# Rescheduling of the layer-0 S5 setup on the vector engine (rotation tables, B matrices) and of the stick-breaking diagonal step across the filler slots

A Trainium2 kernel in raw Bass, reviewed for correctness before it was run.

## The reference

~~~python
import math
import jax
import jax.numpy as jnp
from jax import lax
import numpy as np
D_MODEL = 1024
BATCH = 1
SEQ = 256
DEPTH = 2
HEAD_DIM = 64
RMS_EPS = 1e-6
ROPE_THETA = 10000.0
Q_BLOCK = 128
N_BRANCHES = 3
BRANCH_WIDTH = 512
SSM_WIDTH = BRANCH_WIDTH
SSM_GROUP = 16
SSM_GROUPS = SSM_WIDTH // SSM_GROUP
SSM_STATE = 64
DT_MIN = 0.001
DT_MAX = 0.1
NSA_HEADS = 8
NSA_KV_HEADS = 2
NSA_GROUP = NSA_HEADS // NSA_KV_HEADS
NSA_WIDTH = NSA_HEADS * HEAD_DIM
NSA_KV_COLS = 3 * 2 * NSA_KV_HEADS * HEAD_DIM
NSA_GATE_COLS = 3 * NSA_HEADS
CMP_LEN = 32
CMP_STRIDE = 16
CMP_HIDDEN = 128
SEL_LEN = 64
SEL_TOPK = 16
WINDOW = 512
FORCE_BONUS = 1e6
SB_HEADS = 8
SB_WIDTH = SB_HEADS * HEAD_DIM
D_FF = 2816
CONV_WIDTH = 3
IN_WIDTH = SSM_WIDTH + NSA_WIDTH + NSA_KV_COLS + NSA_GATE_COLS + 3 * SB_WIDTH + N_BRANCHES * D_MODEL
kernel_name = "hybrid_s5_nsa_stickbreak_gated_merge"
def rms_norm(x, g):
    xf = x.astype(jnp.float32)
    y = xf * lax.rsqrt(jnp.mean(xf * xf, axis=-1, keepdims=True) + RMS_EPS)
    return (y * g.astype(jnp.float32)).astype(x.dtype)
def rope_tables(seq_len):
    inv_freq = 1.0 / (ROPE_THETA ** (jnp.arange(0, HEAD_DIM, 2, dtype=jnp.float32) / HEAD_DIM))
    ang = jnp.arange(seq_len, dtype=jnp.float32)[:, None] * inv_freq[None, :]
    return jnp.cos(ang), jnp.sin(ang)
def apply_rope(t, cos, sin):
    t1, t2 = jnp.split(t.astype(jnp.float32), 2, axis=-1)
    c = cos[None, :, None, :]
    s = sin[None, :, None, :]
    return jnp.concatenate([t1 * c - t2 * s, t1 * s + t2 * c], axis=-1).astype(t.dtype)
def split_columns(proj):
    sizes = (SSM_WIDTH, NSA_WIDTH, NSA_KV_COLS, NSA_GATE_COLS, 3 * SB_WIDTH, N_BRANCHES * D_MODEL)
    points = [int(p) for p in np.cumsum(sizes)[:-1]]
    return jnp.split(proj, points, axis=-1)
def masked_softmax(s, mask):
    s = jnp.where(mask, s, -jnp.inf)
    m = jnp.max(s, axis=-1, keepdims=True)
    m = jnp.where(jnp.isfinite(m), m, 0.0)
    e = jnp.exp(s - m)
    return e / jnp.maximum(jnp.sum(e, axis=-1, keepdims=True), 1e-30)
def s5_mixer(u, lam_re, lam_im, log_step, b_re, b_im, c_re, c_im, d_skip, w_glu):
    bsz, seq, _ = u.shape
    f32 = jnp.float32
    ug = u.reshape(bsz, seq, SSM_GROUPS, SSM_GROUP).astype(f32)
    step = jnp.exp(log_step.astype(f32))[:, None]
    lr = lam_re.astype(f32)
    li = lam_im.astype(f32)
    mag = jnp.exp(lr * step)
    a_re = mag * jnp.cos(li * step)
    a_im = mag * jnp.sin(li * step)
    den = lr * lr + li * li
    nr = a_re - 1.0
    f_re = (nr * lr + a_im * li) / den
    f_im = (a_im * lr - nr * li) / den
    br = b_re.astype(f32)
    bi = b_im.astype(f32)
    bb_re = f_re[..., None] * br - f_im[..., None] * bi
    bb_im = f_re[..., None] * bi + f_im[..., None] * br
    x_re = jnp.einsum('bsgi,gpi->bsgp', ug, bb_re)
    x_im = jnp.einsum('bsgi,gpi->bsgp', ug, bb_im)
    a_re_b = jnp.broadcast_to(a_re, x_re.shape)
    a_im_b = jnp.broadcast_to(a_im, x_re.shape)
    def combine(e1, e2):
        a1r, a1i, b1r, b1i = e1
        a2r, a2i, b2r, b2i = e2
        return (a2r * a1r - a2i * a1i,
                a2r * a1i + a2i * a1r,
                a2r * b1r - a2i * b1i + b2r,
                a2r * b1i + a2i * b1r + b2i)
    _, _, h_re, h_im = lax.associative_scan(combine, (a_re_b, a_im_b, x_re, x_im), axis=1)
    y = (jnp.einsum('gip,bsgp->bsgi', c_re.astype(f32), h_re)
         - jnp.einsum('gip,bsgp->bsgi', c_im.astype(f32), h_im)
         + d_skip.astype(f32) * ug)
    y = jax.nn.gelu(y.reshape(bsz, seq, SSM_WIDTH))
    y = y * jax.nn.sigmoid(y @ w_glu.astype(f32))
    return y.astype(u.dtype)
def compress_blocks(t, w1, w2, pos):
    seq = t.shape[1]
    n_cmp = (seq - CMP_LEN) // CMP_STRIDE + 1
    idx = jnp.arange(n_cmp)[:, None] * CMP_STRIDE + jnp.arange(CMP_LEN)[None, :]
    blocks = t[:, idx] + pos[None, None, :, None, :]
    hid = jax.nn.gelu(jnp.einsum('bnlhd,lde->bnhe', blocks, w1))
    return jnp.einsum('bnhe,ed->bnhd', hid, w2)
def selected_attention(qg, k, v, sel_idx):
    bsz, seq, n_kv, n_grp, hd = qg.shape
    n_sel = seq // SEL_LEN
    n_top = sel_idx.shape[-1]
    scale = HEAD_DIM ** -0.5
    kb = k.reshape(bsz, n_sel, SEL_LEN, n_kv, hd).transpose(0, 3, 1, 2, 4)
    vb = v.reshape(bsz, n_sel, SEL_LEN, n_kv, hd).transpose(0, 3, 1, 2, 4)
    gather = jax.vmap(jax.vmap(lambda blocks, ix: blocks[ix]))
    offs = jnp.arange(SEL_LEN)
    n_keys = n_top * SEL_LEN
    def block(i):
        t0 = i * Q_BLOCK
        qi = lax.dynamic_slice_in_dim(qg, t0, Q_BLOCK, axis=1)
        ix = lax.dynamic_slice_in_dim(sel_idx, t0, Q_BLOCK, axis=2)
        kg = gather(kb, ix).reshape(bsz, n_kv, Q_BLOCK, n_keys, hd)
        vg = gather(vb, ix).reshape(bsz, n_kv, Q_BLOCK, n_keys, hd)
        kpos = (ix[..., None] * SEL_LEN + offs).reshape(bsz, n_kv, 1, Q_BLOCK, n_keys)
        tq = (t0 + jnp.arange(Q_BLOCK))[:, None]
        s = jnp.einsum('bqhgd,bhqmd->bhgqm', qi, kg).astype(jnp.float32) * scale
        p = masked_softmax(s, kpos <= tq)
        return jnp.einsum('bhgqm,bhqmd->bqhgd', p, vg.astype(jnp.float32))
    out = lax.map(block, jnp.arange(seq // Q_BLOCK))
    return jnp.moveaxis(out, 0, 1).reshape(bsz, seq, n_kv, n_grp, hd)
def window_attention(qg, k, v):
    bsz, seq, n_kv, n_grp, hd = qg.shape
    scale = HEAD_DIM ** -0.5
    span = WINDOW + Q_BLOCK
    kp = jnp.pad(k, ((0, 0), (WINDOW, 0), (0, 0), (0, 0)))
    vp = jnp.pad(v, ((0, 0), (WINDOW, 0), (0, 0), (0, 0)))
    def block(i):
        t0 = i * Q_BLOCK
        qi = lax.dynamic_slice_in_dim(qg, t0, Q_BLOCK, axis=1)
        ki = lax.dynamic_slice_in_dim(kp, t0, span, axis=1)
        vi = lax.dynamic_slice_in_dim(vp, t0, span, axis=1)
        kpos = t0 - WINDOW + jnp.arange(span)
        tq = t0 + jnp.arange(Q_BLOCK)
        diff = tq[:, None] - kpos[None, :]
        mask = (diff >= 0) & (diff < WINDOW) & (kpos[None, :] >= 0)
        s = jnp.einsum('bqhgd,bkhd->bhgqk', qi, ki).astype(jnp.float32) * scale
        p = masked_softmax(s, mask)
        return jnp.einsum('bhgqk,bkhd->bqhgd', p, vi.astype(jnp.float32))
    out = lax.map(block, jnp.arange(seq // Q_BLOCK))
    return jnp.moveaxis(out, 0, 1).reshape(bsz, seq, n_kv, n_grp, hd)
def nsa_mixer(q, k_all, v_all, gates, w1_k, w2_k, pos_k, w1_v, w2_v, pos_v):
    bsz, seq = q.shape[:2]
    f32 = jnp.float32
    scale = HEAD_DIM ** -0.5
    qg = q.reshape(bsz, seq, NSA_KV_HEADS, NSA_GROUP, HEAD_DIM)
    t_pos = jnp.arange(seq)
    kc = compress_blocks(k_all[:, :, 0], w1_k, w2_k, pos_k)
    vc = compress_blocks(v_all[:, :, 0], w1_v, w2_v, pos_v)
    n_cmp = kc.shape[1]
    cmp_start = jnp.arange(n_cmp) * CMP_STRIDE
    s_cmp = jnp.einsum('bthgd,bnhd->bhgtn', qg, kc).astype(f32) * scale
    p_cmp = masked_softmax(s_cmp, (cmp_start + CMP_LEN - 1)[None, :] <= t_pos[:, None])
    o_cmp = jnp.einsum('bhgtn,bnhd->bthgd', p_cmp, vc.astype(f32))
    n_sel = seq // SEL_LEN
    sel_start = jnp.arange(n_sel) * SEL_LEN
    overlap = ((cmp_start[:, None] < sel_start[None, :] + SEL_LEN)
               & (cmp_start[:, None] + CMP_LEN > sel_start[None, :])).astype(f32)
    p_sel = jnp.einsum('bhgtn,nj->bhtj', p_cmp, overlap)
    blk = jnp.arange(n_sel)[None, :]
    t_blk = (t_pos // SEL_LEN)[:, None]
    valid = blk <= t_blk
    forced = (blk == 0) | (blk == t_blk) | (blk == t_blk - 1)
    rank = jnp.where(valid, p_sel + FORCE_BONUS * forced.astype(f32), -FORCE_BONUS)
    _, sel_idx = lax.top_k(rank, min(SEL_TOPK, n_sel))
    o_slc = selected_attention(qg, k_all[:, :, 1], v_all[:, :, 1], sel_idx)
    o_win = window_attention(qg, k_all[:, :, 2], v_all[:, :, 2])
    g = gates.astype(f32)
    o = g[..., 0:1] * o_cmp + g[..., 1:2] * o_slc + g[..., 2:3] * o_win
    return o.reshape(bsz, seq, NSA_WIDTH).astype(q.dtype)
def stick_breaking_attention(q, k, v):
    bsz, seq, n_h, hd = q.shape
    scale = HEAD_DIM ** -0.5
    kpos = jnp.arange(seq)
    vf = v.astype(jnp.float32)
    def block(i):
        t0 = i * Q_BLOCK
        qi = lax.dynamic_slice_in_dim(q, t0, Q_BLOCK, axis=1)
        z = jnp.einsum('bqhd,bkhd->bhqk', qi, k).astype(jnp.float32) * scale
        tq = t0 + jnp.arange(Q_BLOCK)
        causal = kpos[None, :] < tq[:, None]
        log_rest = jnp.where(causal, jax.nn.log_sigmoid(-z), 0.0)
        after = lax.cumsum(log_rest, axis=3, reverse=True) - log_rest
        w = jnp.where(causal, jnp.exp(jax.nn.log_sigmoid(z) + after), 0.0)
        return jnp.einsum('bhqk,bkhd->bqhd', w, vf)
    out = lax.map(block, jnp.arange(seq // Q_BLOCK))
    return jnp.moveaxis(out, 0, 1).reshape(bsz, seq, n_h, hd).astype(q.dtype)
def conv_ffn(h, w_up, conv_w, conv_b, w_down):
    u = h @ w_up
    c = lax.conv_general_dilated(
        u, conv_w[:, None, :], window_strides=(1,), padding=((CONV_WIDTH - 1, 0),),
        dimension_numbers=('NWC', 'WIO', 'NWC'), feature_group_count=u.shape[-1]) + conv_b
    gate, val = jnp.split(c, 2, axis=-1)
    return (jax.nn.silu(gate) * val) @ w_down
def setup_inputs(seed: int = 0) -> dict:
    key = jax.random.key(seed)
    ks = iter(jax.random.split(key, 32))
    f32 = jnp.float32
    L = DEPTH
    G, P, I = SSM_GROUPS, SSM_STATE, SSM_GROUP
    def nrm(shape, scale):
        return jax.random.normal(next(ks), shape, f32) * scale
    return {
        'x': nrm((BATCH, SEQ, D_MODEL), 1.0),
        'norm_mix': 1.0 + nrm((L, D_MODEL), 0.02),
        'w_in': nrm((L, D_MODEL, IN_WIDTH), D_MODEL ** -0.5),
        'ssm_lam_re': -0.5 + nrm((L, G, P), 0.01),
        'ssm_lam_im': jnp.pi * jnp.arange(P, dtype=f32) + nrm((L, G, P), 0.01),
        'ssm_log_step': jax.random.uniform(next(ks), (L, G), f32, math.log(DT_MIN), math.log(DT_MAX)),
        'ssm_b_re': nrm((L, G, P, I), (2 * I) ** -0.5),
        'ssm_b_im': nrm((L, G, P, I), (2 * I) ** -0.5),
        'ssm_c_re': nrm((L, G, I, P), (2 * P) ** -0.5),
        'ssm_c_im': nrm((L, G, I, P), (2 * P) ** -0.5),
        'ssm_d': nrm((L, G, I), 1.0),
        'ssm_w_glu': nrm((L, SSM_WIDTH, SSM_WIDTH), SSM_WIDTH ** -0.5),
        'cmp_w1_k': nrm((L, CMP_LEN, HEAD_DIM, CMP_HIDDEN), (CMP_LEN * HEAD_DIM) ** -0.5),
        'cmp_w2_k': nrm((L, CMP_HIDDEN, HEAD_DIM), CMP_HIDDEN ** -0.5),
        'cmp_pos_k': nrm((L, CMP_LEN, HEAD_DIM), 0.1),
        'cmp_w1_v': nrm((L, CMP_LEN, HEAD_DIM, CMP_HIDDEN), (CMP_LEN * HEAD_DIM) ** -0.5),
        'cmp_w2_v': nrm((L, CMP_HIDDEN, HEAD_DIM), CMP_HIDDEN ** -0.5),
        'cmp_pos_v': nrm((L, CMP_LEN, HEAD_DIM), 0.1),
        'w_branch': nrm((L, N_BRANCHES, BRANCH_WIDTH, D_MODEL), BRANCH_WIDTH ** -0.5),
        'w_out': nrm((L, D_MODEL, D_MODEL), D_MODEL ** -0.5),
        'norm_ffn': 1.0 + nrm((L, D_MODEL), 0.02),
        'ffn_w_up': nrm((L, D_MODEL, 2 * D_FF), D_MODEL ** -0.5),
        'ffn_conv_w': nrm((L, CONV_WIDTH, 2 * D_FF), CONV_WIDTH ** -0.5),
        'ffn_conv_b': nrm((L, 2 * D_FF), 0.02),
        'ffn_w_down': nrm((L, D_FF, D_MODEL), D_FF ** -0.5),
        'norm_final': 1.0 + nrm((D_MODEL,), 0.02),
    }
def reference(x, norm_mix, w_in, ssm_lam_re, ssm_lam_im, ssm_log_step, ssm_b_re, ssm_b_im,
              ssm_c_re, ssm_c_im, ssm_d, ssm_w_glu, cmp_w1_k, cmp_w2_k, cmp_pos_k,
              cmp_w1_v, cmp_w2_v, cmp_pos_v, w_branch, w_out, norm_ffn, ffn_w_up,
              ffn_conv_w, ffn_conv_b, ffn_w_down, norm_final):
    bsz, seq, _ = x.shape
    cos, sin = rope_tables(seq)
    for l in range(DEPTH):
        h = rms_norm(x, norm_mix[l])
        proj = h @ w_in[l]
        u_ssm, q_nsa, kv_nsa, g_nsa, qkv_sb, g_merge = split_columns(proj)
        o_ssm = s5_mixer(u_ssm, ssm_lam_re[l], ssm_lam_im[l], ssm_log_step[l], ssm_b_re[l],
                         ssm_b_im[l], ssm_c_re[l], ssm_c_im[l], ssm_d[l], ssm_w_glu[l])
        q_b = apply_rope(q_nsa.reshape(bsz, seq, NSA_HEADS, HEAD_DIM), cos, sin)
        kv = kv_nsa.reshape(bsz, seq, 3, 2, NSA_KV_HEADS, HEAD_DIM)
        k_b = apply_rope(kv[:, :, :, 0].reshape(bsz, seq, 3 * NSA_KV_HEADS, HEAD_DIM), cos, sin)
        k_b = k_b.reshape(bsz, seq, 3, NSA_KV_HEADS, HEAD_DIM)
        v_b = kv[:, :, :, 1]
        gates_b = jax.nn.sigmoid(g_nsa).reshape(bsz, seq, NSA_KV_HEADS, NSA_GROUP, 3)
        o_nsa = nsa_mixer(q_b, k_b, v_b, gates_b, cmp_w1_k[l], cmp_w2_k[l], cmp_pos_k[l],
                          cmp_w1_v[l], cmp_w2_v[l], cmp_pos_v[l])
        qkv = qkv_sb.reshape(bsz, seq, 3, SB_HEADS, HEAD_DIM)
        o_sb = stick_breaking_attention(qkv[:, :, 0], qkv[:, :, 1], qkv[:, :, 2]).reshape(bsz, seq, SB_WIDTH)
        branches = jnp.stack([o_ssm, o_nsa, o_sb], axis=2).astype(x.dtype)
        y = jnp.einsum('bsnc,ncd->bsnd', branches, w_branch[l])
        gate = jax.nn.sigmoid(g_merge.reshape(bsz, seq, N_BRANCHES, D_MODEL))
        x = x + (jnp.sum(gate * y, axis=2) @ w_out[l]).astype(x.dtype)
        h = rms_norm(x, norm_ffn[l])
        x = x + conv_ffn(h, ffn_w_up[l], ffn_conv_w[l], ffn_conv_b[l], ffn_w_down[l]).astype(x.dtype)
    return rms_norm(x, norm_final)
_drawn_inputs = setup_inputs
def setup_inputs(seed=0):
    import zlib
    import numpy as np
    out = dict(_drawn_inputs(seed))
    spreads = {}
    factors = {'norm_mix': 3.654,
     'ssm_lam_re': 64.0,
     'ssm_lam_im': 21.269,
     'ssm_log_step': 134.728,
     'ssm_b_re': 37.744,
     'ssm_b_im': 38.024,
     'ssm_c_re': 200.0,
     'ssm_c_im': 200.0,
     'cmp_pos_k': 8.0,
     'cmp_pos_v': 2.757,
     'norm_ffn': 2.922,
     'ffn_conv_b': 2.879,
     'norm_final': 21.88}
    for name, (base, spread) in spreads.items():
        noise = np.random.default_rng([zlib.crc32(name.encode()), seed]).standard_normal(out[name].shape)
        drawn = base * np.exp(spread * noise) if base else spread * noise
        out[name] = jnp.asarray(drawn.astype(out[name].dtype))
    for name, factor in factors.items():
        out[name] = (out[name] * factor).astype(out[name].dtype)
    return out
~~~

## The kernel before

This version passed the check below.

Parts that the change does not touch are left out, as marked.

~~~python
from contextlib import ExitStack
import concourse.bass as bass
from concourse import mybir
F32 = mybir.dt.float32
F32R = mybir.dt.float32r
ALU = mybir.AluOpType
ACT = mybir.ActivationFunctionType
AX = mybir.AxisListType.X
P = 128
D = 1024
T = 256
DEPTH = 2
KD = D // P
NT = T // P
EPS = 1e-6
HD = 64
SCALE = HD ** -0.5
HEADS = 8
CH = 512
JC = CH // P
GROUPS, STATES, GCH = 32, 64, 16
ST = GROUPS * STATES // P
CMP, CSTR = 32, 16
NC = (T - CMP) // CSTR + 1
L2 = CMP // 2
F = 2816
FT = F // P
STEPS = F // (2 * P)
NEG = -1e30
TWO_PI = 6.283185307179586
PI_HIGH = 6.28125
PI_MID = int((TWO_PI - PI_HIGH) * 2 ** 21) / 2 ** 21
PI_PARTS = (PI_HIGH, PI_MID, TWO_PI - PI_HIGH - PI_MID)
MAGIC = 1.5 * 2 ** 23
C_U, C_Q, C_KV = 0, 512, 1024
C_G = 1792
C_SQ, C_SK, C_SV = 1816, 2328, 2840
C_M = 3352
RING = 3
SLOT = 2048
VG = 2 * P + 3 * HEADS
PLAN = ([("vg", k) for k in range(2)]
        + [("pair", C_KV, C_KV + 256), ("pair", C_KV + 512, C_KV + 128)]
        + [("heads", C_Q + P * i, C_Q + CH // 2 + P * i) for i in range(2)]
        + [("in", c + 256 * i) for c in (C_U, C_SQ, C_SK) for i in range(2)]
        + [("wide", C_SV, k) for k in range(2)]
        + [("wide", C_M + D * b + CH * h, k) for b in (1, 2, 0) for h in range(2) for k in range(2)]
        + [("branch", b, h) for b in (1, 2, 0) for h in range(2)]
        + [("out", CH * h, k) for h in range(2) for k in range(2)])
C_FFN = len(PLAN)
CHUNKS = C_FFN + 3 * STEPS
assert CHUNKS % RING == 0
SIDES = [2, 2, 1, 1, 1, 1]
I_U, I_FILL = 6, 8
I_Y = I_FILL + 18
I_OUT = I_Y + 6
LOOP = 4
assert 3 + 2 * LOOP == STEPS
PIECE = SLOT // 2
SPLIT = 3
BY_ROW = ({i for i, p in enumerate(PLAN) if p[0] in ("vg", "wide", "branch", "out")}
          | {C_FFN + 4 + 3 * c for c in range(STEPS - 1)} | {CHUNKS - 1})
PIECES = [(i, e) for i in range(CHUNKS) for e in range(2)]
PIECE_OF = {at: s for s, at in reversed(list(enumerate(PIECES)))}
S_U, S_FILL, S_Y, S_OUT, S_FFN = (PIECE_OF[(i, 0)] for i in (I_U, I_FILL, I_Y, I_OUT, C_FFN))
S_K, S_Q = 4, 8
assert len(PIECES) % SPLIT == 0 and S_Y == S_FILL + 36 and S_OUT == S_Y + 12
TURN = 12
FILL = ([("sbq", 0), ("sbq", 1), ("sbk", 0), ("sbk", 1), ("sbv", 0), ("sbv", 1)]
        + [("gate", b, i) for b in (1, 2, 0) for i in range(4)]
        + [("y", 1, i) for i in range(4)] + [("glu", 0), ("glu", 1)] + [("y", 2, i) for i in range(4)])
U_VG, U_K, U_Q, U_U, U_FILL = 0, 2, 4, 6, 8
U_GLU = U_FILL + 22
U_Y = U_FILL + len(FILL)
U_OUT = U_Y + 4
U_FFN = U_OUT + 4
UNITS = U_FFN + 2 * STEPS
assert UNITS % 2 == 0
def ffn_piece(c, n=0):
    return S_FFN + 2 * n + (4 + 6 * (c - 1) if c else 0)
SLOTS = 2 * len(FILL)
NSA = 16
CMP_HID, CMP_OUT, CMP_S, CMP_T = 0, 2, 3, 6
PAIRS = NSA // 2
ROUNDS = [m for m in range(PAIRS) for _ in range(1 + m % 2)]
NSA_S = {5 + (5 * m) // 2: m for m in range(PAIRS)}
NSA_X = {s + 1: m for s, m in NSA_S.items()}
NSA_R = {s + 2: m for s, m in NSA_S.items()}
NSA_T = {s + 3 + e: 3 * (m // 2) + m % 2 + e for s, m in NSA_S.items() for e in range(1 + m % 2)}
NSA_C = {s + 1: r for s, r in NSA_T.items()}
NSA_V = {s + (4 if 0 < m and m % 2 == 0 else 5): m for s, m in NSA_S.items()}
SB_Z = {s: k for k, s in enumerate((25, 29, 34, 39))}
SB_A = {s + 1: k for s, k in SB_Z.items()}
SB_P = {s + 2: k for s, k in SB_Z.items()}
SB_R = {s + 3 + (k == 2): k for s, k in SB_Z.items()}
SB_M = {s + 1: k for s, k in SB_R.items()}
SB_O = {s + 2: k for s, k in SB_R.items()}
SB_D = {s - (k == 0): k for s, k in SB_M.items()}
S5_X = {4 + (7 * p + 1) // 2: p for p in range(ST // 2)}
S5_T = {s + 1: p for s, p in S5_X.items()}
S5_G = {s + 2 + e: 2 * p + e for s, p in S5_X.items() for e in range(2)}
S5_Y = {s + 5 + (p == 5): p // 2 for s, p in S5_X.items() if p % 2}
TABLE = {0: (4, 10, 5, 6), 1: (4, 10, 6, 7), 2: (10, ST, 5, 6), 3: (10, ST, 6, 7)}
OS_SPLIT = {47: 0, 49: 1}
GELU, ON_SPLIT, OB_SPLIT = 42, 34, 46
SPLIT_AT = {q: S_FILL + 2 + q for q in range(1, 37)} | {(32 if j < 7 else 36) + 2 * j: S_Y + j for j in range(3, 10)}
K_ID, K_ROT, K_TRI, K_NEG1 = 0, 128, 256, 384
K_COS, K_SIN = 512, 768
K_MASK = 1024
K_CMASK = 1280
K_PAR = 1312
K_NPAR = 1314
K_HALF = 1316
K_SUM = 1318
K_ALL = 1350
A_D, A_PK, A_PV, A_PKS = 16, 64, 80, 112
L_RE, L_IM, L_ST = 0, 32, 64
B_W0, B_W1, B_PVS = 0, 22 * 2, 96
C_W2, C_B = 0, 44
def constants():
    import numpy as np
    k = np.zeros((P, K_ALL), np.float32)
    i = np.arange(P)
    k[:, K_ID:K_ID + P] = np.eye(P)
    for m in range(P):
        d = m % HD
        if d < HD // 2:
            k[m + HD // 2, K_ROT + m] = -1.0
        else:
            k[m - HD // 2, K_ROT + m] = 1.0
    k[:, K_TRI:K_TRI + P] = -(i[:, None] >= i[None, :]).astype(np.float32)
    k[:, K_NEG1:K_NEG1 + P] = -1.0
    freq = (np.float32(1.0) / (np.float32(10000.0) ** (np.arange(0, HD, 2, dtype=np.float32) / np.float32(HD))))
    ang = np.arange(T, dtype=np.float32)[:, None] * freq[None, :].astype(np.float32)
    cs, sn = np.cos(ang).T, np.sin(ang).T
    k[:, K_COS:K_COS + T] = np.tile(cs, (4, 1))
    k[:, K_SIN:K_SIN + T] = np.tile(sn, (4, 1))
    k[:, K_MASK + P:K_MASK + 2 * P] = np.where(i[None, :] <= i[:, None], 0.0, NEG)
    for t in range(NT):
        ends = np.arange(NC) * CSTR + CMP - 1
        k[:, K_CMASK + 16 * t:K_CMASK + 16 * t + NC] = np.where(ends[None, :] <= i[:, None] + P * t, 0.0, NEG)
    for w in range(2):
        k[:, K_PAR + w] = ((i // GCH) % 2 == w)
        k[:, K_NPAR + w] = -k[:, K_PAR + w]
        k[:, K_HALF + w] = (i // STATES == w)
    k[i, K_SUM + i % 32] = 1.0
    return k
def kind_of(i):
    return PLAN[i][0] if i < C_FFN else "ffn"
class Tally:
    def __init__(self, sem, name, per_round, start=0, rounds=DEPTH):
        self.sem, self.name, self.per_round, self.start, self.made = sem, name, per_round, start, 0
        self.total = per_round * rounds
    def up(self, n=1):
        self.made += n
        return n
    def last(self):
        return self.start + self.made
    def at(self, r, k):
        return r * self.per_round + (self.start + k)
def build(nc, x, norm_mix, w_in, ssm_lam_re, ssm_lam_im, ssm_log_step, ssm_b_re, ssm_b_im,
          ssm_c_re, ssm_c_im, ssm_d, ssm_w_glu, cmp_w1_k, cmp_w2_k, cmp_pos_k,
          cmp_w1_v, cmp_w2_v, cmp_pos_v, w_branch, w_out, norm_ffn, ffn_w_up,
          ffn_conv_w, ffn_conv_b, ffn_w_down, norm_final, consts, out):
    with ExitStack() as ctx:
        def sb(name, shape, dtype=F32):
            return ctx.enter_context(nc.sbuf_tensor(name, shape, dtype))
        def bank(name):
            return ctx.enter_context(nc.psum_tensor(name, [P, 512], F32))
        tallies = []
        def sem(name, per_round=0, start=0, rounds=DEPTH):
            t = Tally(ctx.enter_context(nc.semaphore(name)), name, per_round, start, rounds)
            tallies.append(t)
# ... lines 174 to 219 left out
        BL = sb("BL", [P, 2, JC, P])
        CL = sb("CL", [P, 2, JC, P])
# ... lines 222 to 245 left out
        CN = cnat[:, :, :, :].rearrange("p c j q -> p (c j q)").rearrange("p (j q) -> p j q", j=JC)
        bx = gate[:, 0:4, :].rearrange("p a b -> p (a b)").rearrange("p (c t i) -> p c t i", c=2, t=ST)
        cx = gate[:, 4:8, :].rearrange("p a b -> p (a b)").rearrange("p (c j q) -> p c j q", c=2, j=JC)
        tmp_d = [gate[:, 8 + 4 * c:12 + 4 * c, :].rearrange("p a b -> p (a b)").rearrange("p (t n) -> p t n", t=ST)
                 for c in range(2)]
        tmp_p = [s5h[:, 2 * c:2 * c + 2].rearrange("p a b t -> p (a b t)").rearrange("p (t n) -> p t n", t=ST)
# ... lines 252 to 596 left out
        def _(pe):
# ... lines 598 to 605 left out
            def piece(l, s, o, turn=0):
                pe.wait_ge(w_lo.sem, w_lo.at(l, s + 1) + turn)
                hi, lo = (w[:, s % SPLIT, :].rearrange("p (k n) -> p k n", k=KD) for w in (wh, wl))
                for k in range(KD):
                    if s == S_FFN and k % JC == 0:
                        pe.wait_ge(h_ready.sem, h_ready.at(l, 11 + k // JC))
                    mm(o, hi[:, k, :], hh[:, k, :], k == 0, False)
# ... lines 613 to 615 left out
            def across(l, s, t, o, first, n, start, stop):
                hi, lo = (w[:, s % SPLIT, 0:2 * n].rearrange("p (k n) -> p k n", k=2) for w in (wh, wl))
                c = slice(P * t, P * t + P)
                for k in range(2):
                    mm(o, hl[:, first + k, c], hi[:, k, :], start and k == 0, False)
                    mm(o, hh[:, first + k, c], lo[:, k, :], False, False)
                    ins = mm(o, hh[:, first + k, c], hi[:, k, :], False, stop and k == 1)
                return ins
            def wide(l, s, r, n, first, at=None):
                pe.wait_ge(w_lo.sem, w_lo.at(l, s + 1))
                for t in range(NT):
# ... lines 627 to 630 left out
                    ins = across(l, s, t, pj[t][:, :], first, CH, r == 0, r == 3)
                    if r == 3 and t == 0:
                        ins.then_inc(wide_done.sem, wide_done.up())
                ins.then_inc(w_used.sem, w_used.up())
# ... lines 635 to 661 left out
            for l in range(DEPTH):
# ... lines 663 to 714 left out
                def filler(q):
# ... lines 716 to 730 left out
                    elif kind == "y":
                        b, i = at
                        r = 2 * (i % 2) + odd
                        e, t = r // 2, r % 2
                        if i < 2 and t == 0:
                            pe.wait_ge(b_split.sem, b_split.at(l, 1 + e if b == 1 else 3))
                        branch_rows(l, S_Y + 4 * (b - 1) + 2 * (i // 2) + e, e, t, n - n % 2, 4 * (b - 1))
# ... lines 738 to 827 left out
                def nsa_values(m):
# ... lines 829 to 834 left out
                    for b in range(2):
                        for k in range(t + 1):
                            for s in range(2):
                                src = pT[:, s, P * (2 * b + k):P * (2 * b + k) + P] if t else \
                                    pT[:, 0, P * (2 * s + b):P * (2 * s + b) + P]
                                ins = mm(outs[s], vn[:, k, b, HD * s:HD * s + HD], src, False, b == 1 and k == t)
                    ins.then_inc(v_done.sem, v_done.up())
                    in_y["o"] += t
# ... lines 843 to 943 left out
                for h in range(2):
                    for r in range(4 - 2 * h):
                        first = 2 * r + JC if r < 2 else 2 * r - JC
                        wide(l, S_OUT + 4 * h + r, r, U_OUT + 2 * h, first,
                             [5 + 2 * (r // 2) + t for t in range(NT)] if h == 0 else None)
                        if h == 0 and r < 2:
                            turn_merged(l, r, 1)
                for t in range(NT):
# ... lines 952 to 976 left out
                def dn(s, c, turn=0, times=1):
                    pe.wait_ge(a_split.sem, a_split.at(l, c + 1) + turn * 2)
                    for k in range(2):
                        pe.wait_ge(w_lo.sem, w_lo.at(l, s + k + 1) + turn * TURN)
                        for t in range(NT):
                            for h in range(2):
                                ins = down(s, k, t, h, times == 1 and c == 0 and k == 0, False)
                        ins.then_inc(w_used.sem, 1)
                        w_used.made += times
# ... lines 986 to 1000 left out
                for t in range(NT):
                    for k in range(2):
                        if t == 0 and k:
                            pe.wait_ge(w_lo.sem, w_lo.at(l, s + 2))
                        for h in range(2):
                            ins = down(s, k, t, h, False, k == 1)
                            if k:
                                ins.then_inc(down_done.sem, down_done.up())
                        if t and k == 0:
                            ins.then_inc(w_used.sem, w_used.up())
                pe.wait_ge(down_done.sem, down_done.at(l, 4))
                pe.sem_inc(w_used.sem, w_used.up())
        @block.scalar
        def _(a):
            A = nc.scalar.activation
# ... lines 1016 to 1037 left out
            def split_hi(l, s, turn=0, times=1):
                i = PIECES[s][0]
                a.wait_ge(landed[i % RING].sem, chunk_at(l, i) + turn * 32)
                if kind_of(i) == "branch" and i < I_Y + 2:
                    a.wait_ge(upper_in[i - I_Y].sem, upper_in[i - I_Y].at(l, 16))
                if i < len(SIDES):
# ... lines 1044 to 1049 left out
            for l in range(DEPTH):
# ... lines 1051 to 1106 left out
                for q in range(SLOTS):
                    f = q // 2
                    if q in SPLIT_AT:
                        split_hi(l, SPLIT_AT[q])
                    if q - 1 in NSA_V and NSA_V[q - 1] % 2:
                        m = NSA_V[q - 1]
                        a.wait_ge(v_done.sem, v_done.at(l, m + 1))
# ... lines 1114 to 1132 left out
                    if q in NSA_R:
# ... lines 1134 to 1141 left out
                        ins.then_inc(s_prob.sem, s_prob.up())
                    if q in SB_M:
                        k = SB_M[q]
                        a.wait_ge(r_done.sem, r_done.at(l, k + 1))
                        for e in range(2):
# ... lines 1147 to 1303 left out
        def _(v):
            TT, TS, STT = nc.vector.tensor_tensor, nc.vector.tensor_scalar, nc.vector.scalar_tensor_tensor
# ... lines 1306 to 1384 left out
            def turns():
# ... lines 1386 to 1407 left out
                v.wait_ge(turns_ready.sem, 1)
            def table(tmp, lo, hi, first, last):
                m = hi - lo
                tc, tn = tab[:, 0, lo:hi, :], tab[:, 1, lo:hi, :]
                for e in range(first, last):
# ... lines 1413 to 1415 left out
                    nn = tn[:, :, n - 1:n].broadcast_to([P, m, n])
                    TT(tc[:, :, n:2 * n], tc[:, :, 0:n], cn, ALU.mult)
                    TT(u, tn[:, :, 0:n], nn, ALU.mult)
                    TT(tn[:, :, n:2 * n], tn[:, :, 0:n], cn, ALU.mult)
                    stepped(TT(w, tc[:, :, 0:n], nn, ALU.mult))
                    TT(tc[:, :, n:2 * n], tc[:, :, n:2 * n], u, ALU.subtract)
                    stepped(TT(tn[:, :, n:2 * n], tn[:, :, n:2 * n], w, ALU.add))
            def s5_b():
                v.wait_ge(mats_in.sem, mats_in.at(0, 16 * 6))
                f, g = w3(tiles_of(fr, 0)), w3(tiles_of(fi, 0))
                TT(bb[:, 0], bnat[:, 0], f, ALU.mult)
                TT(bbt[:, 0], bnat[:, 1], g, ALU.mult)
                TT(bb[:, 1], bnat[:, 1], f, ALU.mult)
                stepped(TT(bbt[:, 1], bnat[:, 0], g, ALU.mult))
                TT(bb[:, 0], bb[:, 0], bbt[:, 0], ALU.subtract)
                stepped(TT(bb[:, 1], bb[:, 1], bbt[:, 1], ALU.add))
                v.wait_ge(bx_clear.sem, 1)
                for c in range(2):
                    nc.vector.tensor_copy(bx[0:STATES, c, :, 0:GCH], bb[0:STATES, c])
                    nc.vector.tensor_copy(bx[STATES:P, c, :, GCH:2 * GCH], bb[STATES:P, c])\
                        .then_inc(bx_ready.sem, bx_ready.up())
            for l in range(DEPTH):
                n = 2 * l
                if l:
                    split_lo(l, 0)
                    x_down(l - 1, 0, 0)
                    x_down(l - 1, 0, 1)
                norm_bias(n, 0)
                if l == 0:
                    v.wait_ge(lam_in.sem, 64)
                    for w in range(DEPTH):
                        rows = slice(L_ST + 32 * w, L_ST + 32 * w + ST)
                        nc.vector.tensor_copy(
                            stP[rows, :].rearrange("t (w p) -> t w p", w=2),
                            lstep[rows, :].rearrange("t (w o) -> t w o", o=1).broadcast_to([ST, 2, HD]))\
                            .then_inc(step_row.sem, 1)
                norm_rows(n, 0)
                if l:
                    x_down(l - 1, 1, 0)
                    turned_lo(l, 1, 0, 0, 0)
                    x_down(l - 1, 1, 1)
                    turned_lo(l, 2, 0, 1, JC)
                    split_lo(l, 1)
                    split_lo(l, 2)
                norm_bias(n, 1)
                norm_rows(n, 1)
                if l == 0:
                    turned_lo(l, 1, 0, 0, 0)
                    turned_lo(l, 2, 0, 1, JC)
                    split_lo(l, 0)
                turned_lo(l, 3, 1, 0, 0)
                turned_lo(l, 4, 1, 1, JC)
                if l == 0:
                    split_lo(l, 1)
                    split_lo(l, 2)
                    angles()
                for s in range(3, 5):
                    split_lo(l, s)
                if l == 0:
                    turns()
                split_lo(l, 5)
                if l == 0:
                    table(tmp_d, 0, ST, 0, 3)
                split_lo(l, 6)
                if l == 0:
                    table(tmp_d, 0, ST, 3, 4)
                split_lo(l, 7)
                if l == 0:
                    table(tmp_d, 0, ST, 4, 5)
                split_lo(l, 8)
                if l == 0:
                    table(tmp_d, 0, 4, 5, 6)
                split_lo(l, 9)
                if l == 0:
                    table(tmp_d, 0, 4, 6, 7)
                split_lo(l, 10)
                if l == 0:
                    s5_b()
                for s in range(11, 13):
                    split_lo(l, s)
                split_lo(l, 13)
                sin_b = kon[:, K_SIN:K_SIN + T].rearrange("p (o t) -> p o t", o=1)
                for n, (o, dst) in enumerate(((bO, kr[:, 0:2, :]), (bX[1], kr[:, 2:3, :]),
                                              (bA, qr[:, 0:2, :]), (bB, qr[:, 2:4, :]))):
                    v.wait_ge(rot_done.sem, rot_done.at(l, n + 1))
                    if n:
                        v.wait_ge(rot_ready.sem, rot_ready.at(l, n))
                    m = dst.shape[1]
                    r2 = rt[:, 0:T * m].rearrange("p (m t) -> p m t", m=m)
                    TT(r2, o[:, 0:T * m].rearrange("p (m t) -> p m t", m=m), sin_b.broadcast_to([P, m, T]), ALU.mult)\
                        .then_inc(dve_step.sem, dve_step.up())
                    v.wait_ge(dve_step.sem, dve_step.last())
                    v.wait_ge(rot_cos.sem, rot_cos.at(l, n + 1))
                    TT(dst, dst, r2, ALU.add).then_inc(rot_ready.sem, rot_ready.up())
                    if n == 1:
                        split_lo(l, 14)
                    if n:
                        split_lo(l, 14 + n)
                v.wait_ge(rot_ready.sem, rot_ready.at(l, 4))
                v.wait_ge(unit_out[1].sem, unit_out[1].at(l, 2))
                v.wait_ge(par_ready.sem, par_ready.at(l, 1))
                nc.vector.memset(blk[:, :, :, NC, :], 0.0)
                k_pos = par[:, 0, A_PK:A_PK + L2], par[:, 0, A_PKS:A_PKS + L2]
                v_pos = par[:, 0, A_PV:A_PV + L2], par[:, 1, B_PVS:B_PVS + L2]
                for c, (src, own, sw) in enumerate(((kr[:, 0, :], *k_pos), (kr[:, 3, :], *v_pos))):
                    rows = src.rearrange("p (m w) -> p m w", w=CSTR)
                    for g in range(2):
                        for w in range(2):
                            pos = (own if g == w else sw)[HD * g:HD * g + HD, :]
                            for b in range(2):
                                h8 = L2 // 2
                                ins = TT(blk[HD * w:HD * w + HD, c, g, 0:NC, h8 * b:h8 * b + h8],
                                         rows[HD * g:HD * g + HD, b:b + NC, w::2],
                                         pos[:, h8 * b:h8 * b + h8].rearrange("p (o a) -> p o a", o=1)
                                         .broadcast_to([HD, NC, h8]), ALU.add)
                    ins.then_inc(blk_ready.sem, blk_ready.up())
                split_lo(l, 18)
                def branch_lo(dst, src):
                    v.wait_ge(b_hi.sem, b_split.last() + 1)
                    TT(hl[:, dst, :], src, hh[:, dst, :].bitcast(F32), ALU.subtract)\
                        .then_inc(b_split.sem, b_split.up())
                v.wait_ge(ng_ready.sem, ng_ready.at(l, 1))
                stepped(TS(ng[:, :, :], ng[:, :, :], 0.5, 0.5, ALU.mult, ALU.add))
                stepped(nc.vector.reciprocal(ginv[:, :, :], ng[:, :, :]))
                def cmp_softmax():
                    v.wait_ge(cs_done.sem, cs_done.at(l, 1))
                    def per_key(n):
                        return cm[:, n, :].rearrange("p (n o) -> p n o", o=1).broadcast_to([P, NSA, NC])
                    cmask = kon[:, K_CMASK:K_CMASK + 16 * NT].rearrange("p (o t c) -> p o t c", o=1, t=NT)
                    for s in range(2):
                        raw = (bA, bO)[s][:, 0:8 * NSA].rearrange("p (i t c) -> p i t c", i=4, c=16)
                        ins = TT(cS.rearrange("p (i s t) c -> p i s t c", i=4, s=2)[:, :, s, :, :],
                                 raw[:, :, :, 0:NC], cmask[:, :, :, 0:NC].broadcast_to([P, 4, NT, NC]), ALU.add)
                    ins.then_inc(dve_step.sem, dve_step.up())
                    v.wait_ge(dve_step.sem, dve_step.last())
                    nc.vector.tensor_reduce(cm[:, 0, :], cS, AX, ALU.max).then_inc(dve_step.sem, dve_step.up())
                    v.wait_ge(dve_step.sem, dve_step.last())
                    TS(cm[:, 0, :], cm[:, 0, :], 0.1 * NEG, None, ALU.max).then_inc(dve_step.sem, dve_step.up())
                    v.wait_ge(dve_step.sem, dve_step.last())
                    TT(cS, cS, per_key(0), ALU.subtract).then_inc(cs_ready.sem, cs_ready.up())
                    v.wait_ge(ce_ready.sem, ce_ready.at(l, 1))
                    nc.vector.tensor_reduce(cm[:, 1, :], cP, AX, ALU.add).then_inc(dve_step.sem, dve_step.up())
                    v.wait_ge(dve_step.sem, dve_step.last())
                    TS(cm[:, 1, :], cm[:, 1, :], 1e-30, None, ALU.max).then_inc(dve_step.sem, dve_step.up())
                    v.wait_ge(dve_step.sem, dve_step.last())
                    nc.vector.reciprocal(cm[:, 1, :], cm[:, 1, :]).then_inc(dve_step.sem, dve_step.up())
                    v.wait_ge(dve_step.sem, dve_step.last())
                    g0 = ng[:, :, :].rearrange("p t (s i b) -> p i s t b", s=2, b=3)
                    TT(cm[:, 2, :].rearrange("p (i s t) -> p i s t", i=4, s=2),
                       cm[:, 1, :].rearrange("p (i s t) -> p i s t", i=4, s=2), g0[:, :, :, :, 0], ALU.mult)\
                           .then_inc(dve_step.sem, dve_step.up())
# ... lines 1567 to 1590 left out
                    nc.vector.reciprocal(rg[:, m % 2, :], rc[:, m % 2, :]).then_inc(s_rec.sem, s_rec.up())
                def halves(ap, m=4):
                    return ap.rearrange("p (m t) -> p m t", m=m)
                def s5_turn(s):
                    v.wait_ge(x5_done.sem, x5_done.at(l, s // 2 + 1))
                    if s >= 6:
                        v.wait_ge(y_done.sem, y_done.at(l, (s - 6) // 4 + 1))
                    for c in range(2):
                        ins = TT(halves(s5as[s % 6][:, c, :]), halves(bX[s % 2][:, :]),
                                 tab[:, c, s:s + 1, :].broadcast_to([P, 4, P]), ALU.mult)
                    ins.then_inc(x5_used.sem, x5_used.up())
                def s5_scan(s):
                    v.wait_ge(x5_turned.sem, x5_turned.at(l, s + 1))
                    decay = tiles_of(mag, l)[:, s:s + 1].broadcast_to([P, P])
                    for b in range(2):
                        for c in range(2):
                            g = s5xs[s % 2][:, c, P * b:P * b + P]
                            ins = nc.vector.tensor_tensor_scan(g, decay, g, s5i[:, 2 + c:3 + c] if b else 0.0,
                                                               ALU.mult, ALU.add)
                        if b:
                            break
                        ins.then_inc(dve_step.sem, dve_step.up())
                        v.wait_ge(dve_step.sem, dve_step.last())
                        gr, gi = s5xs[s % 2][:, 0, P - 1:P], s5xs[s % 2][:, 1, P - 1:P]
                        stepped(TS(s5i[:, 0:2], ends[:, s, 0:2], gr, None, ALU.mult))
                        stepped(STT(s5i[:, 2:4], ends[:, s, 2:4], gi, s5i[:, 0:2], ALU.mult, ALU.add))
                    ins.then_inc(g5_ready.sem, g5_ready.up())
                def table_ends():
                    for n, (src, sign) in enumerate(((0, 1.0), (1, 1.0), (1, -1.0), (0, 1.0))):
                        ins = TS(ends[:, :, n], tab[:, src, :, P - 1], sign, None, ALU.mult)
                    stepped(ins)
                if l:
                    v.wait_ge(tab_ready.sem, 1)
                    table_ends()
                for q in range(SLOTS):
                    f = q // 2
                    if q - 1 in S5_Y:
                        j = S5_Y[q - 1]
                        v.wait_ge(y_done.sem, y_done.at(l, j + 1))
                        STT(yT[:, j, :], uT[:, j, :], par[:, 0, A_D + j:A_D + j + 1],
                            bY[:, 0:T], ALU.mult, ALU.add).then_inc(y_used.sem, y_used.up())
                    if q - 1 in SB_O:
                        k = SB_O[q - 1]
                        v.wait_ge(o_done.sem, o_done.at(l, k + 1))
                        nc.vector.tensor_copy(oB[:, k, :], bO[:, 0:T]).then_inc(ob_ready.sem, ob_ready.up())
                    if q in NSA_X:
                        nsa_max(NSA_X[q])
                    if q in NSA_R:
                        nsa_sum(NSA_R[q])
                    if q in SB_P:
                        k = SB_P[q]
                        v.wait_ge(z_ln.sem, z_ln.at(l, k + 1))
                        if k:
                            v.wait_ge(r_done.sem, r_done.at(l, k))
                        for e in range(2):
                            ins = STT(sbp[:, e, 0:384], (bA, bB)[e][:, 0:384], 0.0, sbw[k % 2][:, e, 0:384], ALU.max, ALU.add)
                        ins.then_inc(z_sp.sem, z_sp.up())
                    if q in S5_T:
                        for e in range(2):
                            s5_turn(2 * S5_T[q] + e)
                    if q == CMP_S + 1:
                        cmp_softmax()
                    kind, *at = FILL[f]
                    n = U_FILL + f
                    if kind == "y" and at[1] % 2:
                        merge(l, n - 1 + q % 2, at[0], at[1] - 1 + q % 2)
                    if q in SPLIT_AT:
                        split_lo(l, SPLIT_AT[q])
                    if q in S5_G:
                        s5_scan(S5_G[q])
                    if l == 0 and q in TABLE:
                        table(tmp_d, *TABLE[q])
                        if q == max(TABLE):
                            table_ends()
                    if q == ON_SPLIT:
                        for k in range(0, JC, 2):
                            branch_lo(slice(k, k + 2), oN[:, k:k + 2, :])
                    if q == OB_SPLIT:
                        branch_lo(slice(4, 8), oB[:, :, :])
                    if q in OS_SPLIT:
                        n = OS_SPLIT[q]
                        u = U_GLU + n
                        v.wait_ge(unit_out[u % 2].sem, unit_out[u % 2].at(l, u // 2 + 1))
                        o = oS[:, 2 * n:2 * n + 2, :]
                        TS(o, o, 0.5, 0.5, ALU.mult, ALU.add).then_inc(dve_step.sem, dve_step.up())
                        v.wait_ge(dve_step.sem, dve_step.last())
                        TT(o, o, yT[:, 2 * n:2 * n + 2, :], ALU.mult).then_inc(os_ready.sem, os_ready.up())
                        branch_lo(slice(2 * n, 2 * n + 2), o)
                split_lo(l, S_Y + 10)
                merge(l, U_Y, 0, 0)
                split_lo(l, S_Y + 11)
                merge(l, U_Y + 1, 0, 1)
                split_lo(l, S_OUT)
                split_lo(l, S_OUT + 1)
                for t in range(NT):
                    merge(l, U_Y + 2 + t, 0, 2 + t)
                    turned_lo(l, 5 + t, t, 0, JC)
                split_lo(l, S_OUT + 2)
                for t in range(NT):
                    turned_lo(l, 7 + t, t, 1, 0)
                    split_lo(l, S_OUT + 3 + t)
                n = 2 * l + 1
                for t in range(NT):
                    x_out(l, t, 0)
                    split_lo(l, S_OUT + 5 + t)
                split_lo(l, S_OUT + 7)
                norm_bias(n, 0)
                norm_bias(n, 1)
                split_lo(l, S_FFN)
                x_out(l, 0, 1)
                norm_rows(n, 0)
                x_out(l, 1, 1)
                turned_lo(l, 9, 0, 0, 0)
                norm_rows(n, 1)
                turned_lo(l, 10, 0, 1, JC)
                split_lo(l, S_FFN + 1)
                turned_lo(l, 11, 1, 0, 0)
                turned_lo(l, 12, 1, 1, JC)
                split_lo(l, S_FFN + 2)
                def taps(n, e, tile, turn=0, times=1):
                    u = unit_out[n % 2]
                    v.wait_ge(cv_last.sem, cv_last.at(l, n - U_FFN + 1) + turn * 4)
                    for back, col in ((1, B_W1), (2, B_W0)):
                        for m in range(2):
                            dst = cv[:, e, T * m + back:T * m + T]
                            ins = STT(dst, pj[n % 2][:, T * m:T * m + T - back],
                                      par[:, 1, bass.ds(tile + (col + m), 1)], dst, ALU.mult, ALU.add)
                        if back == 1:
                            ins.then_inc(cv_mid.sem, 1)
                            v.wait_ge(cv_mid.sem, cv_mid.at(l, n - U_FFN + 1) + turn * 4)
                        else:
                            ins.then_inc(u.sem, 1)
                    cv_mid.made += times
                    u.made += times
                def ffn_step(c, cc, turn=0, times=1):
                    s = ffn_piece(cc)
                    split_lo(l, s + 3, turn, times)
                    if cc:
                        split_lo(l, s + 4, turn, times)
                    taps(U_FFN + 2 * cc, 0, c * 2, turn, times)
                    if cc:
# ... lines 1732 to 1766 left out
        def _(g):
            TT = nc.gpsimd.tensor_tensor
# ... lines 1769 to 1781 left out
            def spread_b(l):
# ... lines 1783 to 1790 left out
                for c in range(2):
# ... lines 1792 to 1794 left out
                    ins.then_inc(bx_ready.sem, bx_ready.up())
            def table(l, lo, hi, first, last):
                m = hi - lo
                tc, tn = tab[:, 0, lo:hi, :], tab[:, 1, lo:hi, :]
# ... lines 1799 to 1812 left out
            for l in range(DEPTH):
# ... lines 1814 to 1848 left out
                for q in range(SLOTS):
                    f = q // 2
                    if q in SB_P:
                        k = SB_P[q]
                        g.wait_ge(z_sp.sem, z_sp.at(l, k + 1))
                        diagonal(sbp[:, :, :]).then_inc(z_spm.sem, z_spm.up())
                    if q in SB_D:
                        k = SB_D[q]
                        g.wait_ge(w_exp.sem, w_exp.at(l, k + 1))
                        diagonal(sbw[k % 2]).then_inc(w_ready.sem, w_ready.up())
# ... lines 1859 to 1861 left out
                    if q in S5_G:
                        s5_back(S5_G[q])
                    if FILL[f][0] == "y" and FILL[f][1] == 2 and FILL[f][2] % 2:
                        add_merged(FILL[f][2] - 1 + q % 2, U_FILL + f - 1 + q % 2)
                for q in range(4):
# ... lines 1867 to 1874 left out
                if l + 1 < DEPTH:
# ... lines 1876 to 1879 left out
                    for j in range(LOOP):
                        product(2, j)
                        table(l + 1, *((0, ST, 0, 4), (0, ST, 4, 5), (0, 8, 5, 6), (0, 8, 6, 7))[j])
                        product(3, j)
                        if j > 1:
                            table(l + 1, *((8, ST, 5, 6), (8, ST, 6, 7))[j - 2])
                    tab_ready.up()
                    g.sem_inc(tab_ready.sem, 1)
                else:
                    product(0)
                    product(1)
                    with g.Fori(0, LOOP) as j:
                        product(2, j, LOOP)
                        product(3, j, LOOP)
        off = [(t.name, t.made, t.total) for t in tallies if t.per_round and t.made != t.total]
        assert not off, off
def kernel(**inputs):
# ... lines 1897 to 1905 left out
    for name in names + ["consts"]:
        a = constants() if name == "consts" else np.ascontiguousarray(inputs[name])
        arrays[f"in_{name}"] = a
        args.append(nc.dram_tensor(f"in_{name}", a.shape, mybir.dt.from_np(a.dtype), kind="ExternalInput").ap())
    args.append(nc.dram_tensor("out", (1, T, D), F32, kind="ExternalOutput").ap())
# ... lines 1911 to 1914 left out
~~~

## The change

The change shortens the vector engine's path ahead of the filler loop in layer 0, so that weight splits 9 to 13 and the rotary work start sooner. The last doublings of the S5 rotation tables and the B-matrix product `s5_b()` move into filler slots, each ahead of the slot that uses its tiles. The GpSimd diagonal mask of the stick-breaking weights is also moved: head pair 0 goes back to its natural slot and head pair 1 is taken one slot early.

~~~diff
--- before.py
+++ after.py
@@ -94,14 +94,14 @@
 SB_P = {s + 2: k for s, k in SB_Z.items()}
 SB_R = {s + 3 + (k == 2): k for s, k in SB_Z.items()}
 SB_M = {s + 1: k for s, k in SB_R.items()}
 SB_O = {s + 2: k for s, k in SB_R.items()}
-SB_D = {s - (k == 0): k for s, k in SB_M.items()}
+SB_D = {s - (k == 1): k for s, k in SB_M.items()}
 S5_X = {4 + (7 * p + 1) // 2: p for p in range(ST // 2)}
 S5_T = {s + 1: p for s, p in S5_X.items()}
 S5_G = {s + 2 + e: 2 * p + e for s, p in S5_X.items() for e in range(2)}
 S5_Y = {s + 5 + (p == 5): p // 2 for s, p in S5_X.items() if p % 2}
-TABLE = {0: (4, 10, 5, 6), 1: (4, 10, 6, 7), 2: (10, ST, 5, 6), 3: (10, ST, 6, 7)}
+TABLE = {1: (0, 4, 5, 6), 2: (0, 4, 6, 7), 5: (4, 10, 5, 6), 6: (4, 10, 6, 7), 8: (10, ST, 5, 6), 10: (10, ST, 6, 7)}
 OS_SPLIT = {47: 0, 49: 1}
 GELU, ON_SPLIT, OB_SPLIT = 42, 34, 46
 SPLIT_AT = {q: S_FILL + 2 + q for q in range(1, 37)} | {(32 if j < 7 else 36) + 2 * j: S_Y + j for j in range(3, 10)}
 K_ID, K_ROT, K_TRI, K_NEG1 = 0, 128, 256, 384
@@ -1482,19 +1482,12 @@
                 split_lo(l, 7)
                 if l == 0:
                     table(tmp_d, 0, ST, 4, 5)
                 split_lo(l, 8)
-                if l == 0:
-                    table(tmp_d, 0, 4, 5, 6)
                 split_lo(l, 9)
-                if l == 0:
-                    table(tmp_d, 0, 4, 6, 7)
                 split_lo(l, 10)
-                if l == 0:
-                    s5_b()
-                for s in range(11, 13):
+                for s in range(11, 14):
                     split_lo(l, s)
-                split_lo(l, 13)
                 sin_b = kon[:, K_SIN:K_SIN + T].rearrange("p (o t) -> p o t", o=1)
                 for n, (o, dst) in enumerate(((bO, kr[:, 0:2, :]), (bX[1], kr[:, 2:3, :]),
                                               (bA, qr[:, 0:2, :]), (bB, qr[:, 2:4, :]))):
                     v.wait_ge(rot_done.sem, rot_done.at(l, n + 1))
@@ -1657,8 +1650,10 @@
                     if q in SPLIT_AT:
                         split_lo(l, SPLIT_AT[q])
                     if q in S5_G:
                         s5_scan(S5_G[q])
+                    if l == 0 and q == 0:
+                        s5_b()
                     if l == 0 and q in TABLE:
                         table(tmp_d, *TABLE[q])
                         if q == max(TABLE):
                             table_ends()
~~~

## The check

The check is the build for the chip, then a run in the instruction-level simulator with its race detector on. The run must end, and the outputs must be finite and agree with the reference within bounds. The ways it can end:

A. it passes
B. a data race: two accesses to the same memory (SBUF, PSUM or DRAM) that nothing orders, a PSUM bank conflict among them
C. a semaphore race: a wait that different increments can meet, or an increment or clear that is not ordered with a wait and can change what the wait sees
D. deadlock or hang: instructions wait on each other for ever, whether the build finds the cycle, the simulator stops, or the run times out
E. NaN or inf turns up in an output or on the way
F. wrong values: finite, but they differ from the reference by more than the check allows
G. a read of memory that was never written or still holds another tile's data, or an access out of bounds
H. the build refuses the kernel: no space, an operand or instruction that the hardware rules do not allow, or a check of the builder such as low-precision accumulation
I. the chip stops the program with an error

## The review, before the run

**Tables against turns.** `ST` is 16. `S5_X` starts at slots 4, 8, 11, 15, 18, 22, 25, 29, so `S5_T` is 5, 9, 12, 16, 19, 23, 26, 30.
- `s5_turn` for tiles 0 and 1 runs in slot 5 and needs all 128 columns of `tab`. `TABLE` finishes tiles 0–3 in slots 1 and 2.
- Tiles 4–9 finish in slot 6; their first turn is in slot 12.
- Tiles 10–15 finish in slot 10; their first turn is in slot 23.

All `tab` tiles are complete in time. The GpSimd back-rotation works on tiles whose scan is done, so it does not meet the later table writes.

**`ends`, the place that deserves the least trust.** `s5_scan` carries the state across its two 128-column halves with `TS(s5i[:, 0:2], ends[:, s, 0:2], gr, ...)` and `STT(s5i[:, 2:4], ends[:, s, 2:4], ...)`.

In layer 0 the only visible writer of `ends` is `table_ends()`, guarded by `if q == max(TABLE)`. Before the change `max(TABLE)` was 3. Now it is 10.

`S5_G` is `{s + 2 + e: 2p + e}`, which gives slot 6 tile 0, slot 7 tile 1, slot 10 tile 2 and slot 11 tile 3. Tiles 0 and 1 are therefore scanned four and three slots before `ends` exists. Tile 2 is scanned in slot 10, but `s5_scan(S5_G[q])` stands above the table block in the loop body, so it also reads first.

The call `table_ends()` under `if l:` covers layer 1 only. This is all one engine's program order, so no wait can rescue it.

At `b == 0` of tile 0 the kernel reads `ends[:, 0, 0:2]` while nothing shown has written it. The simulator fills such memory with NaN. From there `s5i`, the second half of the scan, `y`, the SSM branch and the output would all be NaN. The race detector has nothing to report, because reader and writer are both on the vector engine and `stepped` separates them.

Only an initial write in the omitted lines would close this, and it would then give wrong carries instead, because the values depend on `tab`.

**`s5_b` in slot 0.** It waits on `mats_in` and `bx_clear`, both early. Its `bx_ready` increments keep their count. The prologue's `split_lo(l, 18)` reuses the slot of piece 15, so the tensor engine must be through the U pieces before the vector engine reaches slot 0. A hang needs the tensor engine to wait on `bx_ready` before those pieces. That code is not shown, but the first use of `BL` is in slot 4, so a wait inside or just before the filler loop is likely. A small risk remains, and so does aliasing of `bb` or `bbt`.

**`tmp_d` in `gate[:, 8:16]`.** Gate units start at `f = 6`, slot 12, and the first pair takes pieces 28–31. Piece 31 is split in slot 13, after the slot 10 table, whose updates end in `stepped`. The chain vector `w_lo`, tensor engine, ScalarE write orders the scratch against the gate.

**`bx` in `gate[:, 0:4]`.** Slot 0 is likewise well before any gate unit.

**`SB_D`.** `SB_M` is 29, 33, 39, 43, so the new diagonal slots are 29, 32, 39, 43.
- For k = 0, slot 29 still precedes the output slot 30.
- For k = 1, GpSimd waits in slot 32 for `w_exp` from ScalarE slot 33. That delays `s5_back(15)`, which is not needed before the `S5_Y` slot 34. The tensor engine's slot 32 `r_done` does not appear to depend on it. The old k = 0 placement made the same kind of early wait and passed.
- Order and count of `w_ready` stay at four per layer.

**Split order.** `for s in range(11, 14)` keeps pieces 8 to 13 in sequence, so the `w_lo` counts are unchanged.

**Shapes and build.** Operands, dtypes and allocations are unchanged.

The first fault is the read of `ends` before any write in layer 0. The doubt is only whether it is reported as that read or as the NaN it brings.

Chances: A 5%, B 3%, C 1%, D 5%, E 35%, F 4%, G 46%, H 1%, I 0%.

Forecast: G.

## The result

The version read memory that it had not written, or went out of bounds.

~~~text
RuntimeError: Attempt to read data for sbuf tensor ends (id: 52) accessed memory that's uninitialized
~~~

## The repair

A later version passed the same check. Against the failing version:

~~~diff
--- before.py
+++ after.py
@@ -1602,21 +1602,21 @@
                                                                ALU.mult, ALU.add)
                         if b:
                             break
                         ins.then_inc(dve_step.sem, dve_step.up())
                         v.wait_ge(dve_step.sem, dve_step.last())
                         gr, gi = s5xs[s % 2][:, 0, P - 1:P], s5xs[s % 2][:, 1, P - 1:P]
                         stepped(TS(s5i[:, 0:2], ends[:, s, 0:2], gr, None, ALU.mult))
                         stepped(STT(s5i[:, 2:4], ends[:, s, 2:4], gi, s5i[:, 0:2], ALU.mult, ALU.add))
                     ins.then_inc(g5_ready.sem, g5_ready.up())
-                def table_ends():
+                def table_ends(lo=0, hi=ST):
                     for n, (src, sign) in enumerate(((0, 1.0), (1, 1.0), (1, -1.0), (0, 1.0))):
-                        ins = TS(ends[:, :, n], tab[:, src, :, P - 1], sign, None, ALU.mult)
+                        ins = TS(ends[:, lo:hi, n], tab[:, src, lo:hi, P - 1], sign, None, ALU.mult)
                     stepped(ins)
                 if l:
                     v.wait_ge(tab_ready.sem, 1)
                     table_ends()
                 for q in range(SLOTS):
                     f = q // 2
                     if q - 1 in S5_Y:
                         j = S5_Y[q - 1]
                         v.wait_ge(y_done.sem, y_done.at(l, j + 1))
@@ -1649,20 +1649,21 @@
                         merge(l, n - 1 + q % 2, at[0], at[1] - 1 + q % 2)
                     if q in SPLIT_AT:
                         split_lo(l, SPLIT_AT[q])
                     if q in S5_G:
                         s5_scan(S5_G[q])
                     if l == 0 and q == 0:
                         s5_b()
                     if l == 0 and q in TABLE:
                         table(tmp_d, *TABLE[q])
-                        if q == max(TABLE):
-                            table_ends()
+                        lo, hi, _, last = TABLE[q]
+                        if last == 7:
+                            table_ends(lo, hi)
                     if q == ON_SPLIT:
                         for k in range(0, JC, 2):
                             branch_lo(slice(k, k + 2), oN[:, k:k + 2, :])
                     if q == OB_SPLIT:
                         branch_lo(slice(4, 8), oB[:, :, :])
                     if q in OS_SPLIT:
                         n = OS_SPLIT[q]
                         u = U_GLU + n
                         v.wait_ge(unit_out[u % 2].sem, unit_out[u % 2].at(l, u // 2 + 1))
~~~

## Which parts matter

Each of these was run through the same check:

- only the part of the repair at lines 1611 to 1613 (from `def table_ends():`) of the failing version: read memory that it had not written, or went out of bounds, as before

## Why

**The fault.** In layer 0 the vector engine reads `ends` several filler slots before it first writes it. `ends` holds the last column of the S5 rotation tables, and `s5_scan` uses it to carry the state from the first 128 steps to the second:

`stepped(TS(s5i[:, 0:2], ends[:, s, 0:2], gr, None, ALU.mult))`
`stepped(STT(s5i[:, 2:4], ends[:, s, 2:4], gi, s5i[:, 0:2], ALU.mult, ALU.add))`

In layer 0 `ends` is filled by one call, guarded by `if q == max(TABLE)`. The call under `if l:` serves layer 1 only.

**The arithmetic.** Before the change `TABLE` had keys 0 to 3, so `table_ends()` ran in slot 3. The change spreads the keys over 1, 2, 5, 6, 8 and 10. `max(TABLE)` becomes 10, although the text of the guard is untouched.

The scans did not move. `S5_X` is 4, 8, 11, 15, ... and `S5_G` adds 2 and 3, so tile 0 is scanned in slot 6, tile 1 in slot 7, tile 2 in slot 10 and tile 3 in slot 11. Within one slot `s5_scan(S5_G[q])` stands above the table block.

Tiles 0, 1 and 2 therefore all read `ends` before the call in slot 10. By this count the first such read is the `TS` for tile 0 in slot 6. That matches the message, "Attempt to read data for sbuf tensor ends (id: 52) accessed memory that's uninitialized".

The tables themselves were in time: tiles 0 to 3 finish in slot 2, before the first `s5_turn` in slot 5. The new slots respect the reader of `tab` but not the reader of the value derived from it.

**The repair.** It has two parts.
- `def table_ends(lo=0, hi=ST):` and the sliced `TS` let the routine fill a range of tiles.
- The call site replaces the `max(TABLE)` guard with `if last == 7:` and calls `table_ends(lo, hi)`.

The second part moves the writes. `last == 7` holds at slots 2, 6 and 10, where the last doubling of tiles 0–3, 4–9 and 10–15 completes column `P - 1`. The first scans of those ranges are in slots 6, 13 and 24, so each write now precedes its reads in the engine's program order.

The first part alone was run and failed as before. With the defaults it still fills all 16 tiles, and still in slot 10. The call-site part alone was not run; it would pass two arguments to a routine that takes none, so the signature part is needed to support it.

This is a cure and does not merely quiet the check. `ends` receives values computed from finished tables, and the repaired version passed the same check, which compares values. An early memset of `ends` would have stopped the message but left wrong carries for tiles 0, 1 and 2 (not run).

**Not involved.** The move of `s5_b()` to slot 0, the new `SB_D` and the regrouped `split_lo` calls all remain in the repaired version, which passed. The new `TABLE` slots remain there too: they caused the fault through the single call of `table_ends()` under the guard `max(TABLE)`, which fills all 16 tiles at once; each range of the tables is itself finished before its first `s5_turn`.

**Not settled.** The message names the tensor but not the instruction or the trip; tile 0 in slot 6 comes from counting.

## On a chip

It would do harm on a chip: in layer 0 the carries of tiles 0, 1 and 2 would be computed from whatever bytes `ends` held, so the second 128 steps of those states would be wrong, with no error expected. This rests on the code's program order; what the unwritten bytes hold on a chip is not shown.

## The review in hindsight

The review named both the cause and the letter. The deciding step was to recompute a guard that the diff did not rewrite: "Before the change `max(TABLE)` was 3. Now it is 10." It then listed the `S5_G` slots as numbers (6, 7, 10, 11) and noticed that in slot 10 the scan stands above the table block, which adds tile 2 to the affected tiles.

It also treated `ends` as a buffer of its own, after it had already found `tab` complete in time. A check that stopped at "All `tab` tiles are complete in time" would have missed the fault.

It gave 35% to NaN because it followed the poisoned value through the network. The simulator objected at the read itself, so the 46% for the unwritten read was the better-placed share.

## What to carry to other kernels

When a schedule table is edited, re-evaluate every expression computed from it, such as `max(TABLE)`, because an untouched guard can move with it. List the slot of each write and each read as numbers, and within an equal slot compare the order of the statements in the loop body. Do this for derived buffers as well as for the data that was visibly moved: here the tables were ready in time and the column copied from them was not. If work is split into ranges, check for each range that the step that follows it is also done before that range's first read; here that meant splitting the step into the same ranges.
